# A change to a kernel

A Trainium2 kernel in Tile. Each change is traced through the code before it is run; then its result is given, and at the end why.

## The inputs

From the reference program:

~~~python
D_MODEL = 1024
BATCH = 1
SEQ = 512
DEPTH = 2
GRID_W = 64
CTX_LEN = 256
HEAD_DIM = 64
GROUP_WIDTH = D_MODEL // 4
D_MIX = 4 * GROUP_WIDTH
BLOCK = 128
WINDOW = 128
A_HEADS = GROUP_WIDTH // HEAD_DIM
A_KV = A_HEADS // 2
B_HEADS = GROUP_WIDTH // HEAD_DIM
B_KV = B_HEADS // 2
C_HEADS = GROUP_WIDTH // HEAD_DIM
C_DK = HEAD_DIM
C_DV = HEAD_DIM
C_CHUNK = 128
M_HEADS = GROUP_WIDTH // HEAD_DIM
M_HEADDIM = HEAD_DIM
M_GROUPS = 2
M_DSTATE = 128
M_CONV = 3
M_CHUNK = 128
M_WIDTH = M_HEADS * M_HEADDIM
CONV_CH = M_WIDTH + 2 * M_GROUPS * M_DSTATE
D_FF = 4 * D_MODEL
ROPE_BASE = 10000.0
EPS = 1e-6
SPLIT_SIZES = (
    A_HEADS * HEAD_DIM, A_KV * HEAD_DIM, A_KV * HEAD_DIM,
    B_HEADS * HEAD_DIM, B_KV * HEAD_DIM, B_KV * HEAD_DIM,
    C_HEADS * C_DK, C_HEADS * C_DK, C_HEADS * C_DV, C_HEADS * C_DV,
    4 * C_HEADS,
    M_WIDTH, M_WIDTH, M_GROUPS * M_DSTATE, M_GROUPS * M_DSTATE,
    2 * M_HEADS,
)
N_IN = int(sum(SPLIT_SIZES))
~~~

The reference program's inputs, by name, type and shape:

~~~text
x: float32 [1, 512, 1024]
c: float32 [1, 1024]
ctx: float32 [1, 256, 1024]
c_ctx: float32 [1024]
w_ada: float32 [2, 1024, 6144]
b_ada: float32 [2, 6144]
g_norm1: float32 [2, 1024]
g_norm2: float32 [2, 1024]
w_in: float32 [2, 1024, 3096]
sink_a: float32 [2, 4]
g_q_b: float32 [2, 64]
g_k_b: float32 [2, 64]
b_igate: float32 [2, 2, 4]
b_fgate: float32 [2, 2, 4]
g_mlstm: float32 [2, 256]
conv_w: float32 [2, 3, 768]
conv_b: float32 [2, 768]
a_log: float32 [2, 2, 4]
dt_bias: float32 [2, 2, 4]
d_skip: float32 [2, 4]
g_ssm: float32 [2, 256]
w_out: float32 [2, 1024, 1024]
w_ff1: float32 [2, 1024, 4096]
w_ff2: float32 [2, 4096, 1024]
g_final: float32 [1024]
~~~

## The kernel

This version passes the check below. Parts that the changes do not touch are left out, as marked.

~~~python
from contextlib import ExitStack
import concourse.bass as bass
import concourse.tile as tile
from concourse import mybir
from concourse._compat import with_exitstack
F32 = mybir.dt.float32
F32R = mybir.dt.float32r
I32 = mybir.dt.int32
BF16 = mybir.dt.bfloat16
AF = mybir.ActivationFunctionType
ALU = mybir.AluOpType
AX = mybir.AxisListType
PSUM = bass.MemoryType.PSUM
DRAM = bass.MemoryType.DRAM
P = 128
NL = 512
NX = 256
NT = NX + NL
NJ = NT // P
DEPTH = 2
EPS = 1e-6
BIG = 1e30
C_BADA, C_G1, C_G2, C_CW, C_CB, C_GM, C_GS, C_GB, C_GF = 0, 48, 56, 64, 82, 88, 90, 92, 94
# ... lines 24 to 33 stand in the diff
FILL_A = ((2.94, 4.67), (5.1, 7.62))
ORDERS = ([0, 1, 2, 3, 4, 5], [1, 0, 5, 4, 3, 2])
@with_exitstack
def tile_hybrid_backbone(ctx, tc, xin, cin, wada, win0, win, wout, wf1, wf2, pcol, prow, cst, rope, out):
    nc = tc.nc
    V, S, G, TE, SY = nc.vector, nc.scalar, nc.gpsimd, nc.tensor, nc.sync
    sb = ctx.enter_context(tc.tile_pool(name="sb", bufs=1))
    ps = ctx.enter_context(tc.tile_pool(name="ps", bufs=1, space=PSUM))
    dr = ctx.enter_context(tc.tile_pool(name="dr", bufs=1, space=DRAM))
    cnt = [0]
    def T(shape, dt=F32, tag=None, bufs=1, name=None):
        cnt[0] += 1
        nm = f"{name or tag}_{cnt[0]}"
        return sb.tile(list(shape), dt, tag=tag or nm, bufs=bufs, name=nm)
    slots = [0]
    def k6(role, shape, dt=F32, name="k6"):
        return T(shape, dt, f"k6_{slots[0][role]}", 1, name)
    def k3(shape, dt=F32R, name="k3"):
        return T(shape, dt, "k3", 16, name)
    def k4(shape, dt=F32, name="k4"):
        return T(shape, dt, "k4", 4, name)
    def ta(shape, dt=F32, name="ta"):
        return T(shape, dt, "ta", 5, name)
    def tf(shape, dt=F32, name="tf"):
        return T(shape, dt, "tf", 3, name)
    def th_(shape, dt=F32, name="th"):
        return T(shape, dt, "th", 4, name)
    def sm(shape, tag, dt=F32, bufs=1):
        return T(shape, dt, "s_" + tag, bufs, tag)
    def pt(shape, tag, bufs):
        cnt[0] += 1
        return ps.tile(list(shape), F32, tag=tag, bufs=bufs, name=f"{tag}_{cnt[0]}")
    def bulk(shape=(P, 512)):
        return pt(shape, "bulk", 2)
# ... lines 68 to 71 left out
    def mm(o, l, r, start=True, stop=True):
        return TE.matmul(o, lhsT=l, rhs=r, start=start, stop=stop)
    def act(o, i, f, bias=None, scale=1.0, accum=None):
        kw = {}
        if bias is not None:
            kw["bias"] = bias
        if accum is not None:
            kw["accum_out"] = accum
        return S.activation(o, i, f, scale=scale, **kw)
    def tt(o, a, b, op):
        return V.tensor_tensor(o, a, b, op)
    def ts(o, a, s1, s2_, op0, op1=None):
        if op1 is None:
# ... lines 85 to 88 left out
    def bc(ap, shape, axis=-1):
        return ap.unsqueeze(len(ap.shape) if axis == -1 else axis).to_broadcast(list(shape))
    cs = T((P, NCST), name="cst")
    cc = sm((P, 8, 2), "cc")
    SY.dma_start(cc, cin)
    SY.dma_start(cs, cst)
    ident = cs[:, K_ID:K_ID + P]
    ones = T((P, 1), name="ones")
    G.memset(ones, 1.0)
    onesb = T((P, 1), BF16, name="onesb")
    G.memset(onesb, 1.0)
    zer = T((P, 1), name="zer")
    G.memset(zer, 0.0)
    idb = T((P, P), BF16, name="idb")
    mkp = T((P, P), BF16, name="mkp")
    mkn = T((P, P), BF16, name="mkn")
    pcs, prs, mods = [], [], []
    for l in range(DEPTH):
        pcs.append(T((P, NPC), name="pcol"))
        prs.append(T((P, NPR), name="prow"))
        mods.append(T((P, 2, 48), name="mod"))
        SY.dma_start(pcs[l], pcol[l])
        SY.dma_start(prs[l], prow[l:l + 1, :].to_broadcast([P, NPR]))
    sil = sm((P, 8, 2), "sil")
    sth = sm((P, 8, 2), "sth")
# ... lines 114 to 125 stand in the diff
    last_dma = [None]
    def wload(srcs):
        res = []
        for src in srcs:
            _, nk, n = src.shape
            step = 2 if n <= 256 else 1
            for k in range(0, nk, 2):
                h = T((P, 2, n), F32R, "wh", 6)
                lo = T((P, 2, n), F32R, "wl", 6)
                for q in range(0, 2, step):
                    raw = T((P, step, n), F32, "wraw", 4)
                    last_dma[0] = SY.dma_start(raw, src[:, k + q:k + q + step, :]).ins
                    hv, lv = h[:, q:q + step], lo[:, q:q + step]
                    act(hv, raw, AF.Copy)
                    tt(lv, raw, hv.bitcast(F32), ALU.subtract)
                res += [(h[:, q, :], lo[:, q, :]) for q in range(2)]
        return res
    def rsq(out_, src, scale, eps):
        n = src.shape[1]
        v = sm((P, 24), "rv", bufs=2)[:, 0:n]
        y = sm((P, 24), "ry", bufs=2)[:, 0:n]
        w = sm((P, 24), "rw", bufs=2)[:, 0:n]
        ts(v, src, scale, eps, ALU.mult, ALU.add)
        ts(y.bitcast(I32), v.bitcast(I32), -0.5, float(0x5F3759DF), ALU.mult, ALU.add)
        for it in range(3):
            tt(w, y, y, ALU.mult)
            stt(w, w, -0.5, v, ALU.mult, ALU.mult)
            stt(out_ if it == 2 else y, w, 1.5, y, ALU.add, ALU.mult)
    LAT = slice(NX, NT)
    CTX = slice(0, NX)
    MAPS = (tuple(range(12)), (7, 1, 5, 3, 9, 2, 6, 10, 8, 4, 0, 11))
    XIN_ROLES, XOUT_ROLES = (3, 9, 10, 11), (3, 4, 0, 11)
# ... lines 158 to 241 stand in the diff
        n = len(W)
        for k in range(n):
            h, lo = W[k]
            ah, al = acts[k]
            mm(o, h[:, ms], ah[:, sl], k == 0, False)
            mm(o, h[:, ms], al[:, sl], False, False)
            mm(o, lo[:, ms], ah[:, sl], False, k == n - 1)
        return o
    def tok_group(W, j, acts, n):
        o = bulk((P, n))
        js = slice(j * P, (j + 1) * P)
        for k in range(8):
            h, lo = W[k]
            ah, al = acts[k]
            mm(o, ah[:, js], h, k == 0, False)
            mm(o, ah[:, js], lo, False, False)
            mm(o, al[:, js], h, False, k == 7)
        return o
    def split_act(src, h, lo, sl):
        act(h[:, sl], src, AF.Copy)
        tt(lo[:, sl], src, h[:, sl].bitcast(F32), ALU.subtract)
    class Rms:
        def __init__(self, n, group=8, eng=V, tile=tf):
            self.n, self.nj, self.i, self.group, self.eng, self.tile = n, n // P, 0, group, eng, tile
            self.col = None
        def add(self, x):
            q = self.tile((P, self.n), name="sq")
            act(q, x, AF.Square)
            if self.i % self.group == 0:
                self.part = q
            else:
                self.eng.tensor_tensor(self.part, self.part, q, ALU.add)
            self.i += 1
            if self.i % self.group == 0 or self.i == 8:
                first = self.col is None
                if first:
                    self.col = mx((P, self.nj))
                for i in range(self.nj):
                    mm(self.col[:, i:i + 1], self.part[:, i * P:(i + 1) * P], ones, first and i == 0, self.i == 8 and i == self.nj - 1)
        def row(self):
            r = sm((P, 4), "rc", bufs=2)[:, 0:self.nj]
            rsq(r, self.col, 1.0 / 1024.0, EPS)
            row = mx((P, self.n))
# ... lines 285 to 296 left out
    def norm_chunk(xv, sl, s, sh, row, h, lo, pool=False):
# ... lines 298 to 306 left out
    class Stream:
        def __init__(self):
            self.gen, self.credit, self.total = None, 0.0, 0.0
        def start(self, granules, total):
            assert self.gen is None
            self.gen, self.credit, self.total = self._run(granules), 0.0, total
        def _run(self, granules):
            nxt = granules[0][0]()
            for i, (_, groups) in enumerate(granules):
                W = nxt
# ... lines 317 to 332 left out
    stream = Stream()
    fill = stream.fill
    def g_feat(m, acts, sl, evac):
        def run(W):
            n = sl.stop - sl.start
            o = bulk((P, n))
            ms = slice(m * P, (m + 1) * P)
            for k in range(len(W)):
                h, lo = W[k]
                ah, al = acts[k]
                mm(o, h[:, ms], ah[:, sl], k == 0, False)
                mm(o, h[:, ms], al[:, sl], False, False)
                mm(o, lo[:, ms], ah[:, sl], False, k == len(W) - 1)
                if k < len(W) - 1:
                    yield n / 800.0
            evac(o)
            yield n / 800.0
        return run
    def g_tok(j, acts, n, evac):
        def run(W):
            o = bulk((P, n))
            js = slice(j * P, (j + 1) * P)
            for k in range(8):
                h, lo = W[k]
                ah, al = acts[k]
                mm(o, ah[:, js], h, k == 0, False)
                mm(o, ah[:, js], lo, False, False)
                mm(o, al[:, js], h, False, k == 7)
                if k < 7:
                    yield n / 800.0
            evac(o)
            yield n / 800.0
        return run
    def g_do(f, t=0.05):
        def run(W):
            f()
            yield t
        return run
# ... lines 371 to 373 left out
    def norm1(sl, v):
        row = rms_row(lambda c: xr[c // 2][:, c % 2, sl], sl.stop - sl.start)
# ... lines 376 to 378 left out
    def norm_out(sl):
# ... lines 380 to 384 left out
        row = st.row()
# ... lines 386 to 390 left out
    for l in range(DEPTH):
        slots[0] = MAPS[l]
        need = l < DEPTH - 1
        pc_, pr_, md = pcs[l], prs[l], mods[l]
        first_tok = [2, 3, 4, 5, 0, 1]
        out_tok = first_tok if need else list(range(2, 6))
        segs_out = [LAT, CTX] if need else [LAT]
        def snake(segs):
            return [(0, sl) for sl in segs] + [(1, sl) for sl in segs[::-1]]
        if l == 0:
            hs = new_h()
            def start_x():
                for q in range(4):
                    SY.dma_start(xr[q], xin[:, 2 * q:2 * q + 2, :])
                for sl in (LAT, CTX):
                    row = rms_row(lambda c: xr[c // 2][:, c % 2, sl], sl.stop - sl.start)
# ... lines 407 to 426 left out
        def granule(g, m=None):
            ms = slice(0, 256) if m is None else slice(m * P, (m + 1) * P)
            return wload([win[l, g, kh][:, :, ms] for kh in range(2)])
# ... lines 430 to 464 left out
        def attend_s(a, kv, j):
# ... lines 466 to 482 left out
            for e in range(2):
# ... lines 484 to 513 left out
                if a == "A":
# ... lines 515 to 518 left out
                    scale = 0.125
                else:
                    scale = rq[:, j, hd:hd + 1]
# ... lines 522 to 532 left out
        def attend_v(st, yt, mid, f):
# ... lines 534 to 543 left out
            for i0 in range(0, nblk, 2):
# ... lines 545 to 557 left out
                if prev is not None:
# ... lines 559 to 562 left out
            TE.transpose(pv[:, 256:384], R, ident)
            tm = th_((P, P), name="tm")
            act(tm[0:64], pv[64:128, 0:P], AF.Copy)
            act(tm[64:128], pv[0:64, P:256], AF.Copy)
# ... lines 567 to 569 left out
        def attention(a, y, first, last, done=None):
            units = [(kv, j) for kv in range(2) for j in out_tok]
            nf = sum(2 if j < 2 else (4 if a == "B" else 3) for _, j in units) + len(units)
            f = (stream.total - first - last) / nf
            cur = [attend_s(a, *units[0])]
            fill(first)
            for i, (kv, j) in enumerate(units):
# ... lines 577 to 582 left out
                if done is not None:
                    done(kv, j)
        rp = load_rope()
        W = granule(G_ABV)
        VS = {a: k6(r, (P, 2, NJ, P), F32R, name="VS") for a, r in (("A", 4), ("B", 5))}
        for j in first_tok:
            o = tok_group(W, j, hs, 256)
            ov = o.rearrange("p (a b v) -> p a b v", a=2, b=2)
            for ai, a in enumerate("AB"):
                act(VS[a][:, :, j, 0:64], ov[:, ai], AF.Copy)
                tt(VS[a][:, :, j, 64:128], ov[:, ai], VS[a][:, :, j, 0:64].bitcast(F32), ALU.subtract)
        W = granule(G_ABK, 0)
        khl["A"] = [k6(r, (P, 2, NT), F32R, name="KHL") for r in (6, 7)]
        pl = feat(W, 0, hs, LAT)
        put_k(rotate(pl, None, tf((P, NL), name="ra"), rp), khl["A"], LAT)
# ... lines 598 to 611 stand in the diff
        cum = sm((P, NJ, 16), "cum")
        tot = sm((P, NJ, 16), "tot")
        aS = sm((P, NJ, 8), "aS")
        u = sm((P, NJ, 16), "u")
        crP = sm((P, NJ, 2, 2), "crP")
        drows = dr.tile([P, P], F32, name="drows", tag="drows", bufs=2)
        drv = drows.rearrange("(q r) t -> q (r t)", r=32)
        dt = u
        def gates():
            X = sm((P, NJ, 16), "X")
            ts(u[:, :, 0:8], GT[:, :, 8:16], -1.0, None, ALU.mult)
            V.tensor_copy(u[:, :, 8:16], GT[:, :, 16:24])
            ez = tf((P, 3, NJ, 16), name="ez")
            e, z, q_ = ez[:, 0], ez[:, 1], ez[:, 2]
            stt(e, u, -1.0, u, ALU.mult, ALU.max)
            act(e, e, AF.Exp, scale=-1.0)
# ... lines 628 to 637 left out
            an = sm((P, 8), "an")
            act(an, pr_[:, R_ALOG:R_ALOG + 8], AF.Exp)
            ts(X[:, :, 0:8], u[:, :, 0:8], -1.0, None, ALU.mult)
            stt(X[:, :, 8:16], u[:, :, 8:16], -1.0, an.unsqueeze(1).to_broadcast([P, NJ, 8]), ALU.mult, ALU.mult)
            yield
            cp = bulk((P, 192))
            mm(cp[:, 0:48], cs[:, K_LE:K_LE + P], X[:, :, 0::2])
            mm(cp[:, 48:96], cs[:, K_GE:K_GE + P], X[:, :, 1::2])
            mm(cp[:, 96:192], ones.to_broadcast([P, P]), X)
# ... lines 647 to 649 left out
            tt(aS, GT[:, :, 0:8], cum[:, :, 0:8], ALU.subtract)
            R = th_((P, P), name="R")
            G.memset(R, 0.0)
# ... lines 653 to 665 left out
            mm(me_ps[:, 24:48], RS[:, 0:1].to_broadcast([P, P]), cs[:, K_ID + 32:K_ID + 56])
            ME = sm((P, NJ, 8), "ME")
            for d in range(2):
                V.tensor_copy(ME[:, :, d::2], me_ps[:, d * 24:24 + d * 24].rearrange("p (j h) -> p j h", h=4))
            mp = sm((P, NJ, 8), "mp")
            Mm = sm((P, NJ, 8), "Mm")
# ... lines 672 to 679 left out
            MR = th_((P, 64), name="MR")
            G.memset(MR, 0.0)
# ... lines 682 to 684 left out
            mr_ps = bulk((64, P))
            TE.transpose(mr_ps, MR, ident)
            tt(RS[0:64], RS[0:64], mr_ps, ALU.max)
            SY.dma_start(drows, RS)
            yield
            mt_ps = bulk((P, P))
            TE.transpose(mt_ps, RS, ident)
            tt(E4[:, 0], aS, Mm, ALU.subtract)
            tt(E4[:, 1], mp, Mm, ALU.subtract)
            for d in range(2):
                V.tensor_copy(E4[:, 3, :, d::2], mt_ps[:, d * 32:d * 32 + 24].rearrange("p (j h) -> p j h", h=4))
            tt(E4[:, 2], mp, E4[:, 3], ALU.subtract)
            stt(E4[:, 3], E4[:, 3], -1.0, cum[:, :, 0:8], ALU.mult, ALU.subtract)
# ... lines 698 to 700 left out
            V.tensor_copy(crP[0:64], crv[0:64, :, 0])
            V.tensor_copy(crP[64:128], crv[64:128, :, 1])
            V.tensor_copy(D3[:, 0], cum[:, :, 8:16])
            tt(D3[:, 1], tot[:, :, 8:16], cum[:, :, 8:16], ALU.subtract)
            V.tensor_copy(D3[:, 2], tot[:, :, 8:16])
            act(D3, D3, AF.Exp)
            tt(D3[:, 1], D3[:, 1], dt[:, :, 8:16], ALU.mult)
# ... lines 708 to 714 stand in the diff
        ts(cwh, pc_[:, C_CW:C_CW + 24], 0.5, None, ALU.mult)
        fD = [None] * 3
        zs_ = [None]
        def ev_z(j):
            def run(o):
                if zs_[0] is None:
                    zs_[0] = k6(1, (P, NJ, 256), name="zs")
                tt(GT[:, j, :], o[:, 0:24], pr_[:, R_GATE:R_GATE + 24], ALU.add)
                if j in out_tok:
                    th = tf((P, 256), name="thz")
                    act(th, o[:, 24:280], AF.Tanh, scale=0.5)
                    stt(zs_[0][:, j, :], th, 1.0, o[:, 24:280], ALU.add, ALU.mult)
            return run
        def ev_conv(i, m, sl):
            def run(pp):
                if fD[i] is None:
                    fD[i] = k6((2, 9, 10)[i], (P, 2, NT), name="fD")
                c, n = 2 * i + m, sl.stop - sl.start
                uu = fD[i][:, m, sl]
                act(uu, pp, AF.Identity, scale=cwh[:, 6 + c:7 + c], bias=cwh[:, 18 + c:19 + c])
                stt(uu[:, 1:n], pp[:, 0:n - 1], cwh[:, c:c + 1], uu[:, 1:n], ALU.mult, ALU.add)
                stt(uu[:, 0:n - 1], pp[:, 1:n], cwh[:, 12 + c:13 + c], uu[:, 0:n - 1], ALU.mult, ALU.add)
                th = tf((P, n), name="thd")
                act(th, uu, AF.Tanh)
# ... lines 739 to 752 stand in the diff
        for _ in gsteps:
            pass
        fX, fB, fC = fD
        zs = zs_[0]
        kv_t = {}
        def ev_v(j):
            def run(o):
                if "v1" not in kv_t:
                    kv_t["v1"] = k6(0, (P, NJ, 4, 65), name="v1")
                    G.memset(kv_t["v1"][:, :, :, 64:65], 1.0)
                act(kv_t["v1"][:, j, :, 0:64], o.rearrange("p (h v) -> p h v", v=64), AF.Copy)
            return run
        def ev_c(name, role, m, sl, scale):
            def run(o):
                if name not in kv_t:
# ... lines 768 to 777 stand in the diff
        btok = k6(6, (P, NJ, 256), name="btok")
        for j in range(NJ):
            for src, dst, e in ((fX, xtok, 0), (fB, btok, 1)):
                xp = mx((P, 256))
                for m in range(2):
                    TE.transpose(xp[:, m * P:(m + 1) * P], src[:, m, j * P:(j + 1) * P], ident)
                if e:
                    act(dst[:, j, :], xp, AF.Copy)
                else:
                    V.tensor_copy(dst[:, j, :], xp)
                fill(wt * fD_)
        hst = [k6((8, 7)[d], (P, NJ, 256), name="hst") for d in range(2)]
        for d in range(2):
            G.memset(hst[d][:, ORDERS[d][0], :], 0.0)
        for st in range(5):
            hp = mx((P, 2, 256))
            for d in range(2):
                j = ORDERS[d][st]
                xw = ta((P, 4, 64), name="xw")
# ... lines 797 to 806 left out
        tsl = slice(0 if need else 2, NJ)
        ssD = sm((P, NJ), "ssD")
        def d_raw(j):
            js = slice(j * P, (j + 1) * P)
            raw = mx((P, 2, P))
            for g in range(2):
                mm(raw[:, g, :], fB[:, g, js], fC[:, g, js])
            return raw
        raws = [d_raw(out_tok[0])]
        for ji, j in enumerate(out_tok):
            js = slice(j * P, (j + 1) * P)
            raw = raws[ji]
            CB = k4((P, 2, 4, P), name="CB")
# ... lines 820 to 865 left out
        kT, qT, v1 = kv_t["kT"], kv_t["qT"], kv_t["v1"]
# ... lines 867 to 870 left out
        def ev_o(j):
            return lambda o: act(tho[:, j, :], o, AF.Tanh, scale=0.5)
        def norm_b(dst, sl, g, sqs):
            def run(pp):
                sq = tf((P, sl.stop - sl.start), name="bsq")
                act(sq, pp, AF.Square)
                if sl is LAT:
                    rotate(pp, g, dst, rp)
                else:
                    act(dst, pp, AF.Copy, scale=g)
                sqs.append(sq)
            return run
        kcs = {n: sm((P, NJ, 2), "kc" + n) for n in ("k", "q0", "q1")}
        def col_b(n, sl, sqs):
            def run():
                sq = sqs.pop(0)
                nj, j0 = (sl.stop - sl.start) // P, sl.start // P
                kc = bulk((P, nj, 2))
                for i in range(nj):
                    mm(kc[:, i, :], sq[:, i * P:(i + 1) * P], cs[:, K_HI:K_HI + 2])
# ... lines 891 to 900 left out
        def apply_k(sl):
            def run():
                n = sl.stop - sl.start
                nj, j0 = n // P, sl.start // P
                R = tf((P, nj, P), name="kR")
                V.tensor_copy(R.rearrange("p j (h v) -> p (j h) v", v=64),
                              bc(kcs["k"][:, j0:j0 + nj, :].rearrange("p j h -> p (j h)"), (P, 2 * nj, 64)))
                kw = bulk((P, n))
                for i in range(nj):
                    TE.transpose(kw[:, i * P:(i + 1) * P], R[:, i, :], ident)
                tt(kB[:, sl], kB[:, sl], kw, ALU.mult)
# ... lines 912 to 923 stand in the diff
            return g_do(col_b(f"q{m}", sl, sqq), 0.4)
        gs = [g_do(rsq_b("k")), gq(0, LAT)]
        gs += [gq(0, CTX), cq(0, LAT), cq(0, CTX)] if need else [cq(0, LAT)]
# ... lines 927 to 934 stand in the diff
        for j in range(NJ):
            kp = mx((P, 256))
            for m in range(2):
                TE.transpose(kp[:, m * P:(m + 1) * P], kT[:, m, j * P:(j + 1) * P], ident)
            act(ktok[:, j, :], kp, AF.Copy)
            fill(wt * fC_)
        SC = k6(10, (P, 2, NJ, 2, 65), name="SC")
        for d in range(2):
            G.memset(SC[:, d, ORDERS[d][0]], 0.0)
        for st in range(5):
            kv_ = mx((P, 2, 2, 65))
            for d in range(2):
                j = ORDERS[d][st]
                vw = ta((P, 4, 65), name="vw")
# ... lines 949 to 957 left out
        gmh = sm((P, 2), "gmh")
        ssC = sm((P, NJ * 4), "ssC")
        ts(gmh, pc_[:, C_GM:C_GM + 2], 0.5, None, ALU.mult)
        def c_raw(j):
            js = slice(j * P, (j + 1) * P)
            raw = s2()
            for q in range(2):
                for e in range(2):
                    er = slice(64 * e, 64 * e + 64)
                    mm(raw[:, e, q * P:(q + 1) * P], kT[er, q, js], qT[er, q, js])
            return raw
        asl = slice(0 if need else NX, NT)
        HALVES = [slice(NX, NX + 256), slice(NX + 256, NT)]
# ... lines 971 to 988 left out
        def start_res():
# ... lines 990 to 994 left out
            grs = []
# ... lines 996 to 1014 left out
        for ji, j in enumerate(out_tok):
            js = slice(j * P, (j + 1) * P)
            raw = c_raw(j)
# ... lines 1018 to 1039 left out
            nv = num[:, :, 0:260].rearrange("p e (c v) -> p e c v", v=65)
# ... lines 1041 to 1054 left out
            ys_ = ta((P, 4, 64), name="ys")
            G.tensor_tensor(ys_, yh[:, :, 0], yh[:, :, 1], ALU.add)
            sq = ta((P, 4, 64), name="sqc")
            act(sq, ys_, AF.Square)
            V.tensor_reduce(ssC[:, 4 * j:4 * j + 4], sq, AX.X, ALU.add)
            stt(tho[:, j, :], tho[:, j, :], 1.0, ys_.rearrange("p h v -> p (h v)"), ALU.add, ALU.mult)
            if ji == nout - 2:
                c_norm(out_tok[:nout - 2])
            if ji == nout - 2:
                start_res()
        c_norm(out_tok[nout - 2:])
        fill(FILL_CB[l][0])
        for j in out_tok[:nout - 2]:
# ... lines 1068 to 1070 left out
        for j in out_tok[nout - 2:]:
# ... lines 1072 to 1074 left out
        khl["B"] = [k6(r, (P, 2, NT), F32R, name="KHL") for r in (9, 2)]
        for sl in (LAT, CTX):
            put_k(kB[:, sl], khl["B"], sl)
        for m in range(2):
            eos["B", m] = k6((6, 10)[m], (P, 2, NT), F32R, name="EO")
            for sl in segs_out:
                put_q(qB[:, m, sl], eos["B", m], sl)
# ... lines 1082 to 1087 left out
            if m not in yS:
                yS[m] = k6((7, 1)[m], (P, 2, NT), F32R, name="yS")
            split_act(yB[:, m, sl], yS[m][:, 0, :], yS[m][:, 1, :], sl)
        def done_b(kv, j):
            if j == 5:
                split_b(kv, LAT)
            if j == 1:
# ... lines 1095 to 1101 stand in the diff
        sc2 = [norm_scale(l, v, C_G2, 32) for v in range(2 if need else 1)]
        for c in range(8):
            sh = md[:, 0:2, 24 + c] if need else md[:, 0:1, 24 + c].to_broadcast([P, 2])
            act(h2[c][0][:, NX:NE], sh, AF.Copy)
            tt(h2[c][1][:, NX:NE], sh, h2[c][0][:, NX:NE].bitcast(F32), ALU.subtract)
        ysb = [(yS[m][:, 0, :], yS[m][:, 1, :]) for m in range(2)]
        rms, rowt, late = [Rms(sl.stop - sl.start, 4, V if need else G, ta) for sl, _, _ in fsegs], [], []
        def x_chunk(i, c):
            sl, d, v = fsegs[i]
            xv, sc = xr[c // 2][:, c % 2, sl], sc2[v][:, c:c + 1]
            h, lo = h2[c]
            act(h[:, d], xv, AF.Copy, scale=sc)
            stt(lo[:, d], xv, sc, h[:, d].bitcast(F32), ALU.mult, ALU.subtract)
            rms[i].add(xv)
        def out_part(W, cb, i):
            for m in range(2):
                add_res(feat(W, m, ysb, fsegs[i][0]), fsegs[i][0], 2 * cb + m, 16)
                x_chunk(i, 2 * cb + m)
        def put_row(i):
            sl = fsegs[i][0]
            row = rms[i].row()
            if need or i == 0:
                rowt.append(tf((P, sl.stop - sl.start if need else NL), name="row"))
            act(rowt[-1] if need else rowt[0][:, i * 256:i * 256 + 256], row, AF.Copy)
        for cb in range(4):
            W = wload([wout[l, cb, 1][:, 2:4]])
            out_part(W, cb, 0)
            if cb >= 1:
                late.append((W, cb))
            else:
                out_part(W, cb, 1)
        put_row(0)
# ... lines 1134 to 1141 stand in the diff
            rl = AT_ROLES[b % 2]
# ... lines 1143 to 1150 stand in the diff
                    if b > 0 and k == 0:
                        o = s2()
                    elif b == 0:
                        o = os_[m]
                    ms = slice(m * P, (m + 1) * P)
                    h, lo = W[k]
                    parts = [(o[:, psegs[i][0], 0:psegs[i][1].stop - psegs[i][1].start], psegs[i][1]) for i in pi]
                    for pp, sl in parts:
                        mm(pp, h[:, ms], h2[k][0][:, sl], k == 0, False)
                        mm(pp, h[:, ms], h2[k][1][:, sl], False, False)
                    for pp, sl in parts:
                        mm(pp, lo[:, ms], h2[k][0][:, sl], False, k == 7)
                    if k < 7 or pi[-1] == 0:
                        continue
                    r = k4((P, NT), name="relu")
                    bs = sm((P, 2), "bs", bufs=4)
                    ah, al = at[cb][0][:, m, :], at[cb][1][:, m, :]
                    if need:
                        V.tensor_copy(bs, o[:, 1, NX:NE])
                        evs = [(o[:, 0, :], LAT, 0), (o[:, 1, 0:NX], CTX, 1)]
                    else:
                        V.tensor_copy(bs, o[:, 0, NX:NE])
                        evs = [(o[:, :, 0:256], LAT, 0)]
                    for pp, sl, v in evs:
                        rv, rw = r[:, sl], rowt[v]
                        if not need:
# ... lines 1177 to 1182 left out
        def ahead():
            nonlocal hs
            if l == 0:
                hs = new_h()
                norm1(LAT, 0)
            else:
                norm_out(HALVES[0])
        def ffn2(b, at):
            sls = segs_out if need else (HALVES if b == 7 else [LAT])
            def part(W, cb, sl):
                for m in range(2):
                    n = sl.stop - sl.start
                    pp = bulk() if n == NL or b == 7 else mx((P, n))
                    pp = pp[:, 0:n]
                    ms = slice(m * P, (m + 1) * P)
                    for k in range(4):
                        h, lo = W[k]
                        mm(pp, h[:, ms], at[k][0][:, sl], k == 0, False)
                        mm(pp, h[:, ms], at[k][1][:, sl], False, False)
                        mm(pp, lo[:, ms], at[k][0][:, sl], False, k == 3)
                    add_res(pp, sl, 2 * cb + m, 40)
# ... lines 1204 to 1210 stand in the diff
                        late.append((W, cb, sl))
                    else:
                        part(W, cb, sl)
            for i, a_ in enumerate(late):
                if i == (2, 0)[l]:
                    ahead()
                part(*a_)
        prev = None
        for b in range(8):
            at = ffn1(b)
            if prev is not None:
# ... lines 1222 to 1228 stand in the diff
_INS = ["xin", "cin", "wada", "win0", "win", "wout", "wf1", "wf2", "pcol", "prow", "cst", "rope"]
_OUTS = [((128, 8, 512), "float32")]
def _arrange(inputs):
    import numpy as np
    a = {k: np.asarray(v) for k, v in inputs.items()}
    r = {}
    def feat(t):
        return t.T.reshape(8, 128, -1).transpose(1, 0, 2)
    r["xin"] = np.concatenate([feat(a["ctx"][0]), feat(a["x"][0])], axis=2)
    r["cin"] = np.stack([a["c"][0].reshape(8, 128).T, a["c_ctx"].reshape(8, 128).T], axis=2)
# ... lines 1239 to 1241 left out
    r["wada"] = blocks(a["w_ada"], 256)
    perm = [0] * 64
    for axis in range(2):
        for part in range(2):
            for i in range(16):
                perm[part * 32 + axis * 16 + i] = axis * 32 + part * 16 + i
    perm = np.array(perm)
    def heads(start, n):
        return np.concatenate([start + 64 * h + perm for h in range(n)])
    def run(start, n):
        return np.arange(start, start + n)
# ... lines 1253 to 1255 left out
    eqf = np.concatenate([run(64 * h, 64) for h in eq])
    gates = [2048 + (2 * d + p) * 4 + h for p in range(2) for h in eq for d in range(2)] + hd(3088)
    w = a["w_in"]
    c0 = np.concatenate([np.array(gates), run(2320, 256)])
    r["win0"] = w[:, :, c0].reshape(-1, 8, 128, 280).transpose(0, 2, 1, 3)
    order = [run(1024, 256), run(1280, 256), 1792 + eqf, run(2064, 256), run(2576, 256), run(2832, 256),
             1536 + eqf, heads(0, 4), np.concatenate([heads(256, 2), heads(768, 2)]), heads(512, 4),
             np.concatenate([run(384, 128), run(896, 128)])]
    r["win"] = blocks(w[:, :, np.concatenate(order)], 256)
    r["wout"] = blocks(a["w_out"][:, np.concatenate([run(0, 256), run(768, 256), 512 + eqf, run(256, 256)])], 256)
# ... lines 1266 to 1268 left out
    def cols(v):
        return v.reshape(-1, 128).T
    pc, pr = [], []
    for l in range(depth):
        gb = [np.tile(a[n][l][p], 2)[:, None] for n in ("g_q_b", "g_k_b") for p in (perm,)]
        pc.append(np.concatenate([cols(a["b_ada"][l]), cols(a["g_norm1"][l]), cols(a["g_norm2"][l]),
                                  cols(a["conv_w"][l]), cols(a["conv_b"][l]), cols(a["g_mlstm"][l][eqf]), cols(a["g_ssm"][l])]
                                 + gb + [cols(a["g_final"])], axis=1))
        pr.append(np.concatenate([a["sink_a"][l], a["b_igate"][l].T[eq].reshape(-1), a["b_fgate"][l].T[eq].reshape(-1),
                                  a["dt_bias"][l].T.reshape(-1), a["a_log"][l].T.reshape(-1), a["d_skip"][l]]))
    r["pcol"] = np.stack(pc)
    r["prow"] = np.stack(pr)
    i = np.arange(128)
    cst = np.zeros((128, NCST), np.float32)
    cst[:, K_ID:K_ID + 128] = i[:, None] == i[None, :]
# ... lines 1284 to 1290 stand in the diff
    inv = (10000.0 ** (-np.arange(0, 32, 2, dtype=np.float32) / np.float32(32))).astype(np.float32)
    grid = np.where(((pos % 32) // 16)[:, None] == 0, (t // 64)[None, :], (t % 64)[None, :]).astype(np.float32)
    ang = grid * inv[pos % 16][:, None]
    sgn = np.where(pos < 32, -1.0, 1.0).astype(np.float32)[:, None]
    r["rope"] = np.stack([np.cos(ang), sgn * np.sin(ang)], axis=1).astype(np.float32)
    return {k: np.ascontiguousarray(v) for k, v in r.items()}
def kernel(**inputs):
# ... lines 1298 to 1303 left out
    for name in _INS:
        v = laid[name]
        arrays[f"in_{name}_dram"] = v
        args.append(nc.dram_tensor(f"in_{name}_dram", v.shape, mybir.dt.from_np(v.dtype), kind="ExternalInput").ap())
    for i, (shape, dtype) in enumerate(_OUTS):
        args.append(nc.dram_tensor(f"out_{i}_dram", shape, mybir.dt.from_np(_np.dtype(dtype)), kind="ExternalOutput").ap())
# ... lines 1310 to 1312 left out
    got = r.results[0]["out_0_dram"]
    return _np.ascontiguousarray(got.transpose(2, 1, 0)).reshape(1, 512, 1024)
~~~

## The check

Each version is built for the chip and then run in the instruction-level simulator with its race detector on. The run must end, and the outputs must be finite and agree with the reference within bounds. A version can fail by a data race, a semaphore race, a deadlock, NaN or inf, wrong values, a read of memory that it has not written, or a refusal by the build. The simulator fills memory that was never written with NaN and refuses most reads of bytes that still belong to an earlier tile. Tile gives a tile its slot at its first write; tiles of one tag take their slots in the order in which the code first writes them, while other ready work may be reordered; a deadlock over slots is found when the kernel is built.

## Change 1, to the kernel above

~~~diff
--- before.py
+++ after.py
@@ -24,10 +24,9 @@
 NPC = 102
 R_SINK, R_GATE, R_ALOG, R_DSK = 0, 4, 28, 36
 NPR = 40
-K_ID, K_LE, K_GE, K_HI, K_CV = 0, 128, 256, 384, 386
-NCST = 388
+K_ID, K_LE, K_GE, K_HI = 0, 128, 256, 384
+NCST = 386
 G_CQ, G_CK, G_CO, G_DX, G_DB, G_DC, G_CV, G_AQ, G_ABK, G_BQ, G_ABV = range(11)
-ADA_FIRST = "PDPDPDPDPDPVDVPV"
 FILL_D = ((1.0, 0.75, 0.42, 1.0, 4.6), (0.24, 0.75, 1.15, 0.7, 5.2))
 FILL_C = ((0.5, 0.75, 1.0, 2.0), (0.57, 0.75, 1.3, 3.2))
 FILL_CB = ((2.3, 0.4, 2.0, 4.0, 2.72), (0.67, 0.34, 1.34, 4.0, 0.94))
@@ -114,12 +113,6 @@
     act(sth, cc, AF.Tanh, scale=0.5)
     ts(sil, cc, 0.5, None, ALU.mult)
     stt(sil, sth, 1.0, sil, ALU.add, ALU.mult)
-    silr = sm((P, 8, 4), "silr", F32R)
-    V.tensor_copy(silr[:, :, 0:2], sil)
-    tt(silr[:, :, 2:4], sil, silr[:, :, 0:2].bitcast(F32), ALU.subtract)
-    sil2 = sm((P, 8, 4), "sil2")
-    V.memset(sil2, 0.0)
-    V.tensor_copy(sil2[:, :, 0:2], sil)
     V.tensor_copy(idb, ident)
     ts(mkp, cs[:, K_LE:K_LE + P], BIG, -BIG, ALU.mult, ALU.add)
     ts(mkn, cs[:, K_GE:K_GE + P], BIG, -BIG, ALU.mult, ALU.add)
@@ -158,84 +151,100 @@
     slots[0] = MAPS[0]
     xr = [k6(r, (P, 2, NT), name="x") for r in XIN_ROLES]
     raw_roles = [0, 1, 2, 4, 5, 6, 7, 8]
+    def ada_rows(o, kr):
+        for k, w in kr:
+            g = slice(32 * (k % 4), 32 * (k % 4) + 32)
+            mm(o[g, :], sil[:, k, :].unsqueeze(1).to_broadcast([P, 16, 2]), w, k < 4, k >= 4)
+    def ada_cols(l, cb, row, oc):
+        for m in range(2):
+            TE.transpose(oc[:, m * P:(m + 1) * P], row[:, m * P:(m + 1) * P], ident)
+        r = sm((P, 2, 2), "adr", bufs=2)
+        V.tensor_reduce(r, oc.rearrange("p (m g i v) -> p v m g i", m=2, g=4, v=2)[:, :, :, :, 0], AX.X, ALU.add)
+        tt(mods[l][:, :, 2 * cb:2 * cb + 2], r,
+           pcs[l][:, C_BADA + 2 * cb:C_BADA + 2 * cb + 2].unsqueeze(1).to_broadcast([P, 2, 2]), ALU.add)
     def ada_first(i, cb):
         pt_ = s2()
-        o, oc = pt_[0:4, 0, 0:256], pt_[:, 1, 0:4].rearrange("p (m v) -> p m v", v=2)
+        o, oc = pt_[:, 0, 0:256], pt_[:, 1, 0:256]
         for kh in range(2):
-            mode = ADA_FIRST[(2 * i + kh) % len(ADA_FIRST)]
             if i == 7:
                 raws = [T((P, 2, 256), F32, "wraw", 4) for _ in range(2)]
                 for q in range(2):
                     SY.dma_start(raws[q], wada[0, cb, kh][:, 2 * q:2 * q + 2, :])
-                rk = [raws[k // 2][:, k % 2, :] for k in range(4)]
+                ada_rows(o, [(4 * kh + k, raws[k // 2][:, k % 2, :]) for k in range(4)])
             else:
                 raw = k6(raw_roles[(2 * i + kh) % 8], (P, 4, 256), name="adaw")
                 SY.dma_start(raw, wada[0, cb, kh])
-                raws = [raw]
-                rk = [raw[:, k, :] for k in range(4)]
-            if mode == "D":
-                for k in range(4):
-                    mm(o, sil2[:, 4 * kh + k, :], rk[k], kh == 0 and k == 0, kh == 1 and k == 3)
-                continue
-            E_ = G if mode == "P" else V
-            for k in range(0, 4, 2):
-                h = T((P, 2, 256), F32R, "wh", 6)
-                lo = T((P, 2, 256), F32R, "wl", 6)
-                w = raws[k // 2] if i == 7 else raws[0][:, k:k + 2]
-                act(h, w, AF.Copy)
-                E_.tensor_tensor(lo, w, h.bitcast(F32), ALU.subtract)
-                for q in range(2):
-                    mm(o, silr[:, 4 * kh + k + q, :], h[:, q, :], kh == 0 and k + q == 0, False)
-                    mm(o, silr[:, 4 * kh + k + q, :], lo[:, q, :], False, kh == 1 and k + q == 3)
-        row = tf((4, 256), name="adarow")
+                ada_rows(o, [(4 * kh + k, raw[:, k, :]) for k in range(4)])
+        row = tf((P, 256), name="adarow")
         act(row, o, AF.Copy)
-        for m in range(2):
-            mm(oc[:, m, :], row[:, m * P:(m + 1) * P], cs[0:4, K_CV:K_CV + 2])
-        tt(mods[0][:, :, 2 * cb:2 * cb + 2], oc.rearrange("p m v -> p v m"),
-           pcs[0][:, C_BADA + 2 * cb:C_BADA + 2 * cb + 2].unsqueeze(1).to_broadcast([P, 2, 2]), ALU.add)
-    ada_jobs = [(0, cb, (0, 1)) for cb in range(8, 24)]
-    ada_jobs += [(1, cb, (0, 1) if cb < 8 else (0,)) for cb in range(24)]
-    ada_state = {"i": 0, "pend": []}
-    def ada_finish(keep=0):
-        while len(ada_state["pend"]) > keep:
-            l, cb, vs, accs = ada_state["pend"].pop(0)
-            ap_ = bulk((P, 2, 2))
-            for vi, v in enumerate(vs):
-                for m in range(2):
-                    for t, part in enumerate(accs[vi]):
-                        mm(ap_[:, vi, m:m + 1], part[:, m * P:(m + 1) * P], ones if len(accs[vi]) == 1 else onesb, t == 0, t == len(accs[vi]) - 1)
-            for vi, v in enumerate(vs):
-                tt(mods[l][:, v, 2 * cb:2 * cb + 2], ap_[:, vi, :], pcs[l][:, C_BADA + 2 * cb:C_BADA + 2 * cb + 2], ALU.add)
-    def ada_step(keep=1, gate=None):
-        i = ada_state["i"]
-        ada_finish(keep if i < 24 else 0)
-        if i >= len(ada_jobs):
+        ada_cols(0, cb, row, oc)
+    ada0 = {"i": 8, "pend": None}
+    def ada0_finish():
+        if ada0["pend"] is not None:
+            cb, row = ada0["pend"]
+            ada_cols(0, cb, row, bulk((P, 256)))
+            ada0["pend"] = None
+    def ada0_step(gate=None):
+        ada0_finish()
+        cb = ada0["i"]
+        if cb >= 24:
             return
-        l, cb, vs = ada_jobs[i]
         with ExitStack() as st:
             st.enter_context(tc.high_priority(offset=-1000000))
             if gate is not None:
                 st.enter_context(tc.issue_after(gate))
-            accs = [sm((P, 256), "acc", bufs=4) for _ in vs]
-            for k in range(8):
-                w = T((P, 256), F32, "adar", 2)
-                SY.dma_start(w, wada[l, cb, k // 4][:, k % 4, :])
-                for vi, v in enumerate(vs):
-                    dst = accs[vi] if k == 0 else T((P, 256), F32, "adap", 2)
-                    act(dst, w, AF.Copy, scale=sil[:, k, v:v + 1])
-                    if k > 0:
-                        G.tensor_tensor(accs[vi], accs[vi], dst, ALU.add)
-            parts = [[a] for a in accs]
-            if len(vs) == 1:
-                acc = accs[0]
-                A, B = sm((P, 2, 256), "acc", BF16, 4), sm((P, 256), "acc", BF16, 4)
-                act(A[:, 0, :], acc, AF.Copy)
-                G.tensor_tensor(acc, acc, A[:, 0, :], ALU.subtract)
-                act(A[:, 1, :], acc, AF.Copy)
-                G.tensor_tensor(B, acc, A[:, 1, :], ALU.subtract)
-                parts = [[A[:, 0, :], A[:, 1, :], B]]
-        ada_state["pend"].append((l, cb, vs, parts))
-        ada_state["i"] = i + 1
+            raws = [T((P, 2, 256), F32, "ada", 3) for _ in range(4)]
+            for q in range(4):
+                SY.dma_start(raws[q], wada[0, cb, q // 2][:, 2 * (q % 2):2 * (q % 2) + 2, :])
+        o = bulk((P, 256))
+        ada_rows(o, [(k, raws[k // 2][:, k % 2, :]) for k in range(8)])
+        row = T((P, 256), F32, "adrow", 2)
+        act(row, o, AF.Copy)
+        ada0["pend"] = (cb, row)
+        ada0["i"] = cb + 1
+    ada_state = {"i": 0, "pend": None}
+    def ada_finish():
+        if ada_state["pend"] is None:
+            return
+        cb, parts = ada_state["pend"]
+        ada_state["pend"] = None
+        nv = len(parts)
+        ap_ = bulk((P, 2, 2))
+        for v in range(nv):
+            for m in range(2):
+                for t, part in enumerate(parts[v]):
+                    mm(ap_[:, v, m:m + 1], part[:, m * P:(m + 1) * P], ones if nv == 2 else onesb, t == 0, t == len(parts[v]) - 1)
+        for v in range(nv):
+            tt(mods[1][:, v, 2 * cb:2 * cb + 2], ap_[:, v, :], pcs[1][:, C_BADA + 2 * cb:C_BADA + 2 * cb + 2], ALU.add)
+    def ada_step():
+        ada_finish()
+        cb = ada_state["i"]
+        if cb >= 24:
+            return
+        nv = 2 if cb < 8 else 1
+        with tc.high_priority(offset=-1000000):
+            acc = k4((P, nv, 2, 256), name="acc")
+            for q in range(4):
+                w = ta((P, 2, 256), name="adar")
+                SY.dma_start(w, wada[1, cb, q // 2][:, 2 * (q % 2):2 * (q % 2) + 2, :])
+                for v in range(nv):
+                    dst = acc[:, v] if q == 0 else ta((P, 2, 256), name="adap")
+                    for r in range(2):
+                        act(dst[:, r, :], w[:, r, :], AF.Copy, scale=sil[:, 2 * q + r, v:v + 1])
+                    if q > 0:
+                        G.tensor_tensor(acc[:, v], acc[:, v], dst, ALU.add)
+            for v in range(nv):
+                G.tensor_tensor(acc[:, v, 0, :], acc[:, v, 0, :], acc[:, v, 1, :], ALU.add)
+            parts = [[acc[:, v, 0, :]] for v in range(nv)]
+            if nv == 1:
+                a = acc[:, 0, 0, :]
+                parts = [[th_((P, 256), BF16, name="adb") for _ in range(3)]]
+                act(parts[0][0], a, AF.Copy)
+                G.tensor_tensor(a, a, parts[0][0], ALU.subtract)
+                act(parts[0][1], a, AF.Copy)
+                G.tensor_tensor(parts[0][2], a, parts[0][1], ALU.subtract)
+        ada_state["pend"] = (cb, parts)
+        ada_state["i"] = cb + 1
     def feat(W, m, acts, sl):
         o = bulk((P, sl.stop - sl.start))
         ms = slice(m * P, (m + 1) * P)
@@ -598,14 +607,15 @@
         put_k(feat(W, 0, hs, CTX), khl["A"], CTX)
         W = granule(G_AQ)
         if l == 0:
-            ada_step(gate=last_dma[0])
-            ada_step()
+            ada0_step(gate=last_dma[0])
+            ada0_step()
         for m in range(2):
             eos["A", m] = k6((8, 0)[m], (P, 2, NT), F32R, name="EO")
         for m, sl in snake(segs_out):
             pp = feat(W, m, hs, sl)
             put_q(rotate(pp, None, tf((P, NL), name="ra"), rp) if sl is LAT else pp, eos["A", m], sl)
-        ada_step()
+        if l == 0:
+            ada0_step()
         GT = sm((P, NJ, 24), "GT")
         E4 = sm((P, 4, NJ, 8), "E4")
         D3 = sm((P, 3, NJ, 8), "D3")
@@ -708,7 +718,8 @@
             yield
         gsteps = gates()
         gstep = g_do(lambda: next(gsteps, None))
-        astep = g_do(ada_step)
+        astep = [g_do(ada0_step, 2.0)] if l == 0 else []
+        t_ada = 2.0 * len(astep)
         nout = len(out_tok)
         t_lat, t_ctx, t_tok = 5.12, 2.56, 2.56
         cwh = sm((P, 24), "cwh")
@@ -739,14 +750,14 @@
                 stt(uu, th, 1.0, uu, ALU.add, ALU.mult)
             return run
         grs = [(lambda: wload([win0[l]]),
-                [g_tok(j, hs, 280, ev_z(j)) for j in first_tok] + [gstep, astep])]
+                [g_tok(j, hs, 280, ev_z(j)) for j in first_tok] + [gstep] + astep)]
         for i, g in enumerate((G_DX, G_DB, G_DC)):
             gs = []
             od = snake([LAT, CTX] if need or i < 2 else [LAT])
             gs = [g_feat(m, hs, sl, ev_conv(i, m, sl)) for m, sl in od]
-            gs = gs[:len(od) // 2] + [gstep] + gs[len(od) // 2:] + [gstep]
-            grs.append((lambda g=g: granule(g), gs + [astep]))
-        stream.start(grs, 6 * 2.8 + 4 * (t_lat + t_ctx) + 2 * (t_lat + (t_ctx if need else 0)))
+            gs = gs[:len(od) // 2] + [gstep] + (astep if i < 2 else []) + gs[len(od) // 2:] + [gstep]
+            grs.append((lambda g=g: granule(g), gs + astep))
+        stream.start(grs, 6 * 2.8 + 4 * (t_lat + t_ctx) + 2 * (t_lat + (t_ctx if need else 0)) + 6 * t_ada)
         yA = k6(3, (P, 2, NT), name="yA")
         attention("A", yA, *FILL_A[l])
         stream.flush()
@@ -768,10 +779,10 @@
                     kv_t[name] = k6(role, (P, 2, NT), name=name)
                 act(kv_t[name][:, m, sl], o, AF.Copy, scale=scale)
             return run
-        grs = [(lambda: granule(G_CV), [g_tok(j, hs, 256, ev_v(j)) for j in first_tok] + [astep]),
-               (lambda: granule(G_CK), [g_feat(m, hs, sl, ev_c("kT", 2, m, sl, 1.0)) for m, sl in snake([LAT, CTX])] + [astep]),
-               (lambda: granule(G_CQ), [g_feat(m, hs, sl, ev_c("qT", 6, m, sl, 0.125)) for m, sl in snake(segs_out)] + [astep])]
-        stream.start(grs, 6 * t_tok + 2 * (t_lat + t_ctx) + 2 * (t_lat + (t_ctx if need else 0)))
+        grs = [(lambda: granule(G_CV), [g_tok(j, hs, 256, ev_v(j)) for j in first_tok] + astep),
+               (lambda: granule(G_CK), [g_feat(m, hs, sl, ev_c("kT", 2, m, sl, 1.0)) for m, sl in snake([LAT, CTX])] + astep),
+               (lambda: granule(G_CQ), [g_feat(m, hs, sl, ev_c("qT", 6, m, sl, 0.125)) for m, sl in snake(segs_out)] + astep)]
+        stream.start(grs, 6 * t_tok + 2 * (t_lat + t_ctx) + 2 * (t_lat + (t_ctx if need else 0)) + 3 * t_ada)
         wt, wu, wa, wb, wc = FILL_D[l]
         fD_ = stream.total / (12 * wt + 10 * wu + nout * (wa + wb) + wc)
         xtok = k6(11, (P, NJ, 256), name="xtok")
@@ -912,12 +923,12 @@
             return run
         sqk, sqq = [], []
         jq = 0 if need else 2
-        grs = [(lambda: granule(G_CO), [g_tok(j, hs, 256, ev_o(j)) for j in out_tok] + [astep])]
+        grs = [(lambda: granule(G_CO), [g_tok(j, hs, 256, ev_o(j)) for j in out_tok] + astep)]
         gs = []
         for sl in (LAT, CTX):
             gs += [g_feat(0, hs, sl, norm_b(kB[:, sl], sl, gb[:, 1:2], sqk))]
         gs += [g_do(col_b("k", sl, sqk), 0.4) for sl in (LAT, CTX)]
-        grs.append((lambda: granule(G_ABK, 1), gs + [astep]))
+        grs.append((lambda: granule(G_ABK, 1), gs + astep))
         def gq(m, sl):
             return g_feat(m, hs, sl, norm_b(qB[:, m, sl], sl, gb[:, 0:1], sqq))
         def cq(m, sl):
@@ -927,8 +938,8 @@
         gs += [g_do(apply_k(LAT), 0.5), g_do(apply_k(CTX), 0.5), gq(1, LAT), g_do(rsq_b("q0", jq))]
         gs += [gq(1, CTX), cq(1, LAT), cq(1, CTX)] if need else [cq(1, LAT)]
         gs += [g_do(rsq_b("q1", jq))]
-        grs.append((lambda: granule(G_BQ), gs + [astep]))
-        stream.start(grs, nout * t_tok + 2 * (t_lat + (t_ctx if need else 0)) + t_lat + t_ctx + 4)
+        grs.append((lambda: granule(G_BQ), gs + astep))
+        stream.start(grs, nout * t_tok + 2 * (t_lat + (t_ctx if need else 0)) + t_lat + t_ctx + 4 + 3 * t_ada)
         wt, wu, wa, wb = FILL_C[l]
         fC_ = stream.total / (6 * wt + 10 * wu + (nout - 1) * (wa + wb))
         ktok = k6(9, (P, NJ, 256), name="ktok")
@@ -1095,7 +1106,9 @@
                 split_b(kv, CTX)
         attention("B", yB, FILL_CB[l][3], 0.0, done_b)
         stream.flush()
-        ada_step()
+        if l == 0:
+            ada0_step()
+            ada0_finish()
         NE = NX + 2
         h2 = [(k3((P, NE + NL), name="h"), k3((P, NE + NL), name="hl")) for _ in range(8)]
         fsegs = [(LAT, slice(NE, NE + NL), 0), (CTX, slice(0, NX), 1)] if need else [(HALVES[0], slice(0, 256), 0), (HALVES[1], slice(NE, NE + 256), 0)]
@@ -1134,8 +1147,6 @@
         for W, cb in late:
             out_part(W, cb, 1)
         put_row(1)
-        if l == 0:
-            ada_finish()
         AT_ROLES = ((9, 2, 6, 10), (8, 7, 1, 5))
         psegs = [(0, slice(NE, NE + NL)), (1, slice(0, NE))] if need else [(0, slice(0, NE)), (1, slice(NE, NE + 256))]
         def ffn1(b):
@@ -1143,8 +1154,8 @@
             at = [(k6(rl[2 * i], (P, 2, NT), F32R, name="ah"), k6(rl[2 * i + 1], (P, 2, NT), F32R, name="al")) for i in range(2)]
             for cb in range(2):
                 W = wload([wf1[l, 2 * b + cb, kh] for kh in range(2)])
-                if cb or b < 2:
-                    ada_step(0 if b == 1 and cb else 1)
+                if l == 0 and (cb or b < 2):
+                    ada_step()
                 os_ = [s2(), s2()] if b == 0 else None
                 ks = [(m, [i], k) for i in range(2) for m in range(2) for k in range(8)] if b == 0 else [(m, [0, 1], k) for m in range(2) for k in range(8)]
                 for m, pi, k in ks:
@@ -1204,7 +1215,7 @@
             late = []
             for cb in range(4):
                 W = wload([wf2[l, b, cb]])
-                if cb in (0, 2):
+                if l == 0 and cb in (0, 2):
                     ada_step()
                 for i, sl in enumerate(sls):
                     if b == 7 and cb >= 1 and i == len(sls) - 1:
@@ -1222,7 +1233,7 @@
                 ffn2(b - 1, prev)
             prev = at
         ffn2(7, prev)
-        while l == 0 and ada_state["i"] < len(ada_jobs):
+        while l == 0 and ada_state["i"] < 24:
             ada_step()
         ada_finish()
     norm_out(HALVES[1])
@@ -1284,7 +1295,6 @@
     cst[:, K_LE:K_LE + 128] = i[:, None] <= i[None, :]
     cst[:, K_GE:K_GE + 128] = i[:, None] >= i[None, :]
     cst[:, K_HI:K_HI + 2] = (i[:, None] // 64) == np.arange(2)[None, :]
-    cst[0:4, K_CV:K_CV + 2] = (np.arange(4)[:, None] % 2) == np.arange(2)[None, :]
     r["cst"] = cst
     t = np.arange(512)
     pos = i % 64
~~~

### Trace

1. The diff in order.
 - Constants: `K_CV` and `ADA_FIRST` go; `NCST` is 386.
 - `silr` and `sil2` are removed.
 - `ada_rows` writes 32-partition groups of one PSUM tile. `ada_cols` transposes, reduces into `adr` (2 slots) and adds into `mods`.
 - `ada_first` uses both halves of an `s2()` tile and a full-height `tf` row.
 - `ada0_step` is new: tag `ada` (3 slots), `adrow` (2), `bulk`.
 - `ada_step` now does layer 1 only, with tags `k4`, `ta`, `th`.
 - `astep` becomes a list, empty for l = 1, and the stream totals gain `t_ada`.
 - Calls move: `ada0_finish` after attention B, `ada_step` only in layer 0's FFN, tail bound 24.
 - The `cst` column for `K_CV` goes.

2. Stationary operand in `ada_rows`. `sil[:, k, :]` is [128,2], broadcast to [128,16,2], so 32 columns with values alternating v = 0,1. The output `o[g, :]` is 32 partitions by 256, starting at 0, 32, 64 or 96. The Trainium skill's TensorE page allows those column tiles. A zero-step stationary operand already occurs in `ones.to_broadcast([P, P])`. Both operands are fp32.

3. Do the four start flags destroy each other's sums? k = 0..3 have start true on quadrants 0..3; k = 4..7 have start false on the same quadrants. The Trainium skill's PSUM page says a first matmul clears bits over its bank times the quadrants written. So k = 1 clears quadrant 1 only, and k = 4 finds quadrant 0's bits set and adds. All 128 partitions are written before `act(row, o, AF.Copy)`. In `ada_first` kh 0 supplies k 0..3 and kh 1 supplies 4..7, in PE order.

4. Index arithmetic in `ada_cols`. Row partition is 32g + 2i + v. After transposition, column is 128m + 32g + 2i + v, which matches `(m g i v)` with i = 16. Taking i = 0 leaves [P, v, m, g], and the X reduction sums g, giving [P, v, m]. Group g holds k = g and k = g + 4, so the sum covers all eight chunks. The bias broadcasts over v, matching `mods[l][:, :, 2cb:2cb+2]`. The second transpose touches other columns and nothing accumulates across them. `oc` is written in all 256 columns.

5. `ada` has three slots but four tiles are loaded before any matmul. Can that lock? The fourth DMA needs tile 0 released, thus matmuls k = 0 and 1. Those need only tile 0's DMA, `sil` and a `bulk` slot. Earlier `bulk` tiles depend on earlier weights, never on tile 3. Matmuls 6 and 7 come last on the PE. Other ready work, including weight DMAs, may be placed while the fourth waits, so the dependency chain is 0 → mm 0,1 → DMA 3 → mm 6,7, without a cycle. The next call's tiles queue behind in tag order. The gate is an earlier `last_dma[0]`, which depends on none of these.

6. Does `ada0` cover cb 8..23 in time? Calls: 2 after G_AQ, 1 after the Q loop, then 1 + 2 + 2 + 1 = 6 in the D stream, 3, 3, and 1 after attention B. That is 16, starting from 8, so the last is 23, followed by `ada0_finish()`. Gate columns 16..23 are cb 8..11. Cb 11 is the fourth step and is finished by the fifth, inside the D stream, before `start_res`. Columns 24..47 are read from `sc2` and `h2` onward, after the finish.

7. Pacing. The D stream has six steps of 2.0, matching `6 * t_ada`; the other two have three. Could a faster stream overwrite a role still in use? For l = 0 the total during D is 52.08 and the weights sum to 12 + 7.5 + 8.52 + 4.6 = 32.62. After the 12 fills of the transpose loop, which reads `fX` (role 2), credit is 19.2. `kT` (role 2) is first written near 17.36 + 4.48 = 21.8, later than that. `qT` (role 6) comes near 39.2, about 75 percent, while the state loop ends at about 60 percent. The printed order stays usable.

8. `ada_step` tiles. Calls in layer 0: `ffn1` gives 2 + 2 + 6 = 10, `ffn2` gives 16, so 26 for 24 blocks. Call 24 is in `ffn2(6)`, and call 25 at `ffn2(7)` cb 0 finishes block 23, before `ahead()` reads `mods[1]`. Layer 1 reads v = 1 only in norm 1, columns 0..15, which are cb 0..7 with nv = 2.

9. Slots of those tiles. `acc` is at most 1024 floats, equal to `CB` in `k4`; one is pending beside the `relu` tiles, with four slots. `ta` tiles are 2048 bytes, as the 512-wide `Rms` squares; q = 0 writes `acc` directly, and each later `adap` is consumed by the Pool add before more are needed. `adb` is 512 bytes, equal to a `th` tile. Three stay pending of four. The next step issues `ada_finish()` first, whose matmuls release them, so the second new write can proceed.

10. Values and readers. Chunk 2q + r is scaled by `sil[:, 2q+r, v]`; the four q sums are added, then r = 0 and r = 1. Every `acc[:, v, r]` is written at q = 0. The three bf16 parts telescope into fp32 precision and meet `onesb`; for nv = 2 the fp32 parts meet `ones`. In `ap_`, each column's group is complete before the next start, which clears bits and not data. With nv = 1 only `ap_[:, 0]` is read. Pool touches SBUF tiles only.

11. Space. Freed: `silr` and `sil2` 256 bytes, `acc` 4096, `adar` 2048, `adap` 2048, together 8448. Added: `ada` 6144, `adrow` 2048, `adr` 32 (64 if padded), together at most 8256. There is no growth, and PSUM tags keep their counts. `NCST` sizes both the tile and the host array. Omitted lines could hold another use of a removed name; nothing printed shows one.

12. Weighing. The riskiest new access is the fourth `ada` load into a slot still held by the first, closed by `ada_rows` needing only the first tile for k = 0 and 1. Next is the quadrant-wise start in `mm(o[g, :], ..., k < 4, k >= 4)`, closed by the clear being per quadrant. No fault stands; the forecast is a pass, with residual doubt over the builder's handling of the three-slot load and the 3-D stationary operand.

Verdict before the run: it passes the check (chance of passing: 82 in 100).

### Result

The version was refused by the build.

~~~text
AssertionError: matmul: the stationary operand (lhsT) lowers to [[16, 128], [0, 16], [1, 2]], which must be a [K, M] pattern with exactly one free dimension (got 3 dims including the partition dim); slice or rearrange lhsT so its free dims merge (the compiler back end: "RHS AP can only have one free dimension")
  line 422, in tile_hybrid_backbone: ada_first(2 * q + i, (4 + q, q)[i])
  line 177, in ada_first: ada_rows(o, [(4 * kh + k, raw[:, k, :]) for k in range(4)])
  line 157, in ada_rows: mm(o[g, :], sil[:, k, :].unsqueeze(1).to_broadcast([P, 16, 2]), w, k < 4, k >= 4)
  line 72, in mm: return TE.matmul(o, lhsT=l, rhs=r, start=start, stop=stop)
~~~

## Trying a fix

The build refuses the first `mm` of `ada_rows`, at k = 0. `sil[:, k, :].unsqueeze(1).to_broadcast([P, 16, 2])` lowers to partitions [16, 128] and two free dims, [0, 16] and [1, 2]. A step of 0 over 16 followed by a step of 1 over 2 cannot merge, and without `perf_mode=DoubleRow` a stationary operand may have only one free dim. `ones.to_broadcast([P, P])`, which step 2 cites, has a single free dim, so it is no precedent. The change's `ada_rows` line set this off, for both callers. A repair needs 32 evenly stepped, written columns whose first two are `sil[:, k, 0:2]`. `ada_cols` keeps only i = 0, so the other 30 may hold any finite values. A window from 2k to 2k + 32 over a 46-column tile with a zero tail supplies this without sixteen copies per chunk.

~~~diff
--- before.py
+++ after.py
@@ -109,5 +109,7 @@
         SY.dma_start(pcs[l], pcol[l])
         SY.dma_start(prs[l], prow[l:l + 1, :].to_broadcast([P, NPR]))
-    sil = sm((P, 8, 2), "sil")
+    silw = sm((P, 46), "sil")
+    G.memset(silw[:, 16:46], 0.0)
+    sil = silw[:, 0:16].rearrange("p (k v) -> p k v", v=2)
     sth = sm((P, 8, 2), "sth")
     act(sth, cc, AF.Tanh, scale=0.5)
@@ -155,5 +157,5 @@
         for k, w in kr:
             g = slice(32 * (k % 4), 32 * (k % 4) + 32)
-            mm(o[g, :], sil[:, k, :].unsqueeze(1).to_broadcast([P, 16, 2]), w, k < 4, k >= 4)
+            mm(o[g, :], silw[:, 2 * k:2 * k + 32], w, k < 4, k >= 4)
     def ada_cols(l, cb, row, oc):
         for m in range(2):
~~~

Each window is one run of 32 fp32 columns, and k = 7 ends exactly at 46. All columns are written, so all 128 output partitions stay finite and i = 0 still carries chunk k. The tile grows from 64 to 184 bytes, 192 if padded, inside the 192 bytes that step 11 left over. The remaining risk is a fault the early refusal hid, in the quadrant starts, the reduction's pattern or the `ada` slots; none is visible in the printed code. Chance of passing: 77 in 100.

The patched version passed the check.

The build accepts the window operand, and the whole check passes, so the quadrant starts, the reduction's pattern and the `ada` slots raised no fault either; the patched version was not run on a chip. The patch cures the fault for the check. It gives up only the repeats in rows 2 to 31 of each group, which `ada_cols` never uses. No run tested the memset alone.

## Why change 1 failed

The rule that decides the case comes from the build's message: in a matmul without `perf_mode=DoubleRow`, however the steps look, the free dimensions of `lhsT` must merge into one. Before the change, `silr[:, 4 * kh + k + q, :]` and `sil2[:, 4 * kh + k, :]` each gave four adjacent columns, a single free dimension of step 1, and the `mm` in `ada_first` was therefore accepted.

On a chip. The build refuses this version, so no program exists and nothing reaches a chip.

The trace in hindsight. Step 2 went wrong. It cleared the new stationary operand with "A zero-step stationary operand already occurs in `ones.to_broadcast([P, P])`". The zero step was compared and the dimension count was not.

The printed line `sil[:, k, :].unsqueeze(1).to_broadcast([P, 16, 2])` shows three dimensions with the partition, so writing out its steps would have settled the case. Step 12 did name the "3-D stationary operand" as residual doubt, yet still forecast a pass.

The later counts hold on recounting: 16 calls of `ada0_step`, 26 calls of `ada_step` inside the FFN functions, a stream total of 52.08, and 8448 bytes freed.

To carry over. When a change builds a matmul's `lhsT` as a new view, with `unsqueeze` and `to_broadcast` or otherwise, write its [step, count] list and, without `perf_mode=DoubleRow`, check that the free dimensions merge into one. A precedent with a zero step in a single free dimension does not cover a repeated group of two or more columns.
